# Filler TensorE matmuls added to the attention loop of a fused transformer-layer kernel

A Trainium2 kernel in raw Bass, reviewed for correctness before it was run.

## The reference

~~~python
import math
import jax, jax.numpy as jnp
from jax import lax
import numpy as np
D_MODEL = 1024
BATCH = 1
SEQ = 512
DEPTH = 1
SSM_CH = 16
D_SSM = 512
SSM_GROUPS = D_SSM // SSM_CH
SSM_STATE = 64
N_HEADS = 8
HEAD_DIM = 64
D_ATTN = N_HEADS * HEAD_DIM
D_MIX = D_SSM + D_ATTN
IDX_HEADS = 8
IDX_DIM = 64
TOPK_MAX = 256
Q_BLOCK = 128
D_FF = 2816
CONV_W = 3
ROPE_THETA = 10000.0
EPS = 1e-6
D_IN_PROJ = D_SSM + 3 * D_ATTN + IDX_HEADS * IDX_DIM + IDX_DIM + IDX_HEADS
kernel_name = "hymba_s5_dsa_convffn_adaln"
def _rmsnorm(x, g):
    xf = x.astype(jnp.float32)
    return xf * lax.rsqrt(jnp.mean(xf * xf, axis=-1, keepdims=True) + EPS) * g.astype(jnp.float32)
def _modulate(xn, shift, scale):
    return xn * (1.0 + scale[:, None, :].astype(jnp.float32)) + shift[:, None, :].astype(jnp.float32)
def _rope(x, pos):
    d = x.shape[-1]
    inv = ROPE_THETA ** (-jnp.arange(0, d, 2, dtype=jnp.float32) / d)
    ang = pos.astype(jnp.float32)[..., None] * inv
    cos = jnp.cos(ang)[:, :, None, :]
    sin = jnp.sin(ang)[:, :, None, :]
    xf = x.astype(jnp.float32)
    x1, x2 = xf[..., : d // 2], xf[..., d // 2:]
    return jnp.concatenate([x1 * cos - x2 * sin, x1 * sin + x2 * cos], axis=-1)
def _s5_mixer(u, log_dt, a_re, a_im, b_re, b_im, c_re, c_im, d_skip, w_glu, b_glu):
    bsz, L, _ = u.shape
    uf = u.astype(jnp.float32).reshape(bsz, L, SSM_GROUPS, SSM_CH)
    dt = jnp.exp(log_dt.astype(jnp.float32))[:, None]
    lr = a_re.astype(jnp.float32)
    li = a_im.astype(jnp.float32)
    mag = jnp.exp(lr * dt)
    lb_re = mag * jnp.cos(li * dt)
    lb_im = mag * jnp.sin(li * dt)
    den = lr * lr + li * li
    nr, ni = lb_re - 1.0, lb_im
    coef_re = (nr * lr + ni * li) / den
    coef_im = (ni * lr - nr * li) / den
    br = b_re.astype(jnp.float32)
    bi = b_im.astype(jnp.float32)
    bb_re = coef_re[..., None] * br - coef_im[..., None] * bi
    bb_im = coef_re[..., None] * bi + coef_im[..., None] * br
    bu_re = jnp.einsum('blgc,gpc->blgp', uf, bb_re)
    bu_im = jnp.einsum('blgc,gpc->blgp', uf, bb_im)
    a_re_t = jnp.broadcast_to(lb_re, bu_re.shape)
    a_im_t = jnp.broadcast_to(lb_im, bu_im.shape)
    def combine(e1, e2):
        a1r, a1i, b1r, b1i = e1
        a2r, a2i, b2r, b2i = e2
        return (a2r * a1r - a2i * a1i,
                a2r * a1i + a2i * a1r,
                a2r * b1r - a2i * b1i + b2r,
                a2r * b1i + a2i * b1r + b2i)
    _, _, xr, xi = lax.associative_scan(combine, (a_re_t, a_im_t, bu_re, bu_im), axis=1)
    y = (jnp.einsum('blgp,gcp->blgc', xr, c_re.astype(jnp.float32))
         - jnp.einsum('blgp,gcp->blgc', xi, c_im.astype(jnp.float32))
         + d_skip.astype(jnp.float32).reshape(SSM_GROUPS, SSM_CH) * uf)
    y = jax.nn.gelu(y.reshape(bsz, L, D_SSM))
    return y * jax.nn.sigmoid(y @ w_glu.astype(jnp.float32) + b_glu.astype(jnp.float32))
def _dsa_mixer(q, k, v, qi, ki, wi):
    bsz, L = q.shape[0], q.shape[1]
    topk = min(TOPK_MAX, L // 4)
    nblk = L // Q_BLOCK
    scale = 1.0 / math.sqrt(HEAD_DIM)
    key_pos = jnp.arange(L, dtype=jnp.int32)
    def to_blocks(t):
        t = t.reshape((bsz, nblk, Q_BLOCK) + t.shape[2:])
        return jnp.moveaxis(t, 1, 0)
    def one_block(args):
        qb, qib, wib, start = args
        qpos = start + jnp.arange(Q_BLOCK, dtype=jnp.int32)
        s_h = jnp.einsum('bthd,bsd->bths', qib, ki)
        s_idx = jnp.einsum('bths,bth->bts', jax.nn.relu(s_h), wib)
        causal = key_pos[None, :] <= qpos[:, None]
        s_idx = jnp.where(causal[None], s_idx, -jnp.inf)
        _, sel = lax.top_k(s_idx, topk)
        valid = sel <= qpos[None, :, None]
        kg = jax.vmap(lambda kk, ii: kk[ii])(k, sel)
        vg = jax.vmap(lambda vv, ii: vv[ii])(v, sel)
        logits = jnp.einsum('bthd,btkhd->bhtk', qb, kg) * scale
        logits = jnp.where(valid[:, None], logits, -jnp.inf)
        p = jax.nn.softmax(logits, axis=-1)
        return jnp.einsum('bhtk,btkhd->bthd', p, vg.astype(jnp.float32))
    starts = jnp.arange(nblk, dtype=jnp.int32) * Q_BLOCK
    out = lax.map(one_block, (to_blocks(q), to_blocks(qi), to_blocks(wi), starts))
    out = jnp.moveaxis(out, 0, 1)
    return out.reshape(bsz, L, D_ATTN)
def _causal_dwconv(h, w, b):
    L = h.shape[1]
    hp = jnp.pad(h, ((0, 0), (CONV_W - 1, 0), (0, 0)))
    out = b.astype(jnp.float32)
    for j in range(CONV_W):
        out = out + w[j].astype(jnp.float32) * hp[:, j:j + L, :]
    return out
def setup_inputs(seed: int = 0) -> dict:
    key = jax.random.key(seed)
    ks = jax.random.split(key, 32)
    f32 = jnp.float32
    nrm = lambda k, shape, s: (jax.random.normal(k, shape, f32) * s)
    Dp = DEPTH
    x = jax.random.normal(ks[0], (BATCH, SEQ, D_MODEL), f32)
    c = jax.random.normal(ks[1], (BATCH, D_MODEL), f32)
    positions = jnp.broadcast_to(jnp.arange(SEQ, dtype=jnp.int32), (BATCH, SEQ))
    w_ada = nrm(ks[2], (Dp, D_MODEL, 6 * D_MODEL), 0.5 * D_MODEL ** -0.5)
    b_ada = nrm(ks[3], (Dp, 6 * D_MODEL), 0.02)
    norm_mix = 1.0 + nrm(ks[4], (Dp, D_MODEL), 0.02)
    w_in = nrm(ks[5], (Dp, D_MODEL, D_IN_PROJ), D_MODEL ** -0.5)
    ssm_log_dt = jax.random.uniform(ks[6], (Dp, SSM_GROUPS), f32, math.log(1e-3), math.log(1e-1))
    ssm_a_re = -0.5 + nrm(ks[7], (Dp, SSM_GROUPS, SSM_STATE), 0.01)
    ssm_a_im = (math.pi * jnp.arange(SSM_STATE, dtype=f32))[None, None, :] + nrm(ks[8], (Dp, SSM_GROUPS, SSM_STATE), 0.01)
    ssm_b_re = nrm(ks[9], (Dp, SSM_GROUPS, SSM_STATE, SSM_CH), (2 * SSM_CH) ** -0.5)
    ssm_b_im = nrm(ks[10], (Dp, SSM_GROUPS, SSM_STATE, SSM_CH), (2 * SSM_CH) ** -0.5)
    ssm_c_re = nrm(ks[11], (Dp, SSM_GROUPS, SSM_CH, SSM_STATE), (2 * SSM_STATE) ** -0.5)
    ssm_c_im = nrm(ks[12], (Dp, SSM_GROUPS, SSM_CH, SSM_STATE), (2 * SSM_STATE) ** -0.5)
    ssm_d = nrm(ks[13], (Dp, D_SSM), 1.0)
    ssm_w_glu = nrm(ks[14], (Dp, D_SSM, D_SSM), D_SSM ** -0.5)
    ssm_b_glu = nrm(ks[15], (Dp, D_SSM), 0.01)
    q_norm = 1.0 + nrm(ks[16], (Dp, HEAD_DIM), 0.02)
    k_norm = 1.0 + nrm(ks[17], (Dp, HEAD_DIM), 0.02)
    out_norm_ssm = 1.0 + nrm(ks[18], (Dp, D_SSM), 0.02)
    out_norm_attn = 1.0 + nrm(ks[19], (Dp, D_ATTN), 0.02)
    w_out = nrm(ks[20], (Dp, D_MIX, D_MODEL), D_MIX ** -0.5)
    norm_ffn = 1.0 + nrm(ks[21], (Dp, D_MODEL), 0.02)
    w_up = nrm(ks[22], (Dp, D_MODEL, 2 * D_FF), D_MODEL ** -0.5)
    conv_w = nrm(ks[23], (Dp, CONV_W, 2 * D_FF), CONV_W ** -0.5)
    conv_b = nrm(ks[24], (Dp, 2 * D_FF), 0.01)
    w_down = nrm(ks[25], (Dp, D_FF, D_MODEL), D_FF ** -0.5)
    return {"x": x, "c": c, "positions": positions, "w_ada": w_ada, "b_ada": b_ada,
            "norm_mix": norm_mix, "w_in": w_in, "ssm_log_dt": ssm_log_dt,
            "ssm_a_re": ssm_a_re, "ssm_a_im": ssm_a_im, "ssm_b_re": ssm_b_re,
            "ssm_b_im": ssm_b_im, "ssm_c_re": ssm_c_re, "ssm_c_im": ssm_c_im,
            "ssm_d": ssm_d, "ssm_w_glu": ssm_w_glu, "ssm_b_glu": ssm_b_glu,
            "q_norm": q_norm, "k_norm": k_norm, "out_norm_ssm": out_norm_ssm,
            "out_norm_attn": out_norm_attn, "w_out": w_out, "norm_ffn": norm_ffn,
            "w_up": w_up, "conv_w": conv_w, "conv_b": conv_b, "w_down": w_down}
def reference(x, c, positions, w_ada, b_ada, norm_mix, w_in, ssm_log_dt, ssm_a_re, ssm_a_im,
              ssm_b_re, ssm_b_im, ssm_c_re, ssm_c_im, ssm_d, ssm_w_glu, ssm_b_glu,
              q_norm, k_norm, out_norm_ssm, out_norm_attn, w_out, norm_ffn, w_up,
              conv_w, conv_b, w_down):
    bsz, L, _ = x.shape
    h = x.astype(jnp.float32)
    cs = jax.nn.silu(c.astype(jnp.float32))
    for l in range(DEPTH):
        mod = cs @ w_ada[l].astype(jnp.float32) + b_ada[l].astype(jnp.float32)
        sh1, sc1, g1, sh2, sc2, g2 = jnp.split(mod, 6, axis=-1)
        hn = _modulate(_rmsnorm(h, norm_mix[l]), sh1, sc1)
        proj = hn @ w_in[l].astype(jnp.float32)
        o = 0
        u = proj[..., o:o + D_SSM]; o += D_SSM
        q = proj[..., o:o + D_ATTN].reshape(bsz, L, N_HEADS, HEAD_DIM); o += D_ATTN
        k = proj[..., o:o + D_ATTN].reshape(bsz, L, N_HEADS, HEAD_DIM); o += D_ATTN
        v = proj[..., o:o + D_ATTN].reshape(bsz, L, N_HEADS, HEAD_DIM); o += D_ATTN
        qi = proj[..., o:o + IDX_HEADS * IDX_DIM].reshape(bsz, L, IDX_HEADS, IDX_DIM); o += IDX_HEADS * IDX_DIM
        ki = proj[..., o:o + IDX_DIM]; o += IDX_DIM
        wi = proj[..., o:o + IDX_HEADS] * (IDX_HEADS ** -0.5 * IDX_DIM ** -0.5)
        y_ssm = _s5_mixer(u, ssm_log_dt[l], ssm_a_re[l], ssm_a_im[l], ssm_b_re[l], ssm_b_im[l],
                          ssm_c_re[l], ssm_c_im[l], ssm_d[l], ssm_w_glu[l], ssm_b_glu[l])
        qr = _rope(_rmsnorm(q, q_norm[l]), positions)
        kr = _rope(_rmsnorm(k, k_norm[l]), positions)
        qir = _rope(qi, positions)
        kir = _rope(ki[:, :, None, :], positions)[:, :, 0, :]
        y_attn = _dsa_mixer(qr, kr, v, qir, kir, wi)
        y_mix = jnp.concatenate([_rmsnorm(y_ssm, out_norm_ssm[l]),
                                 _rmsnorm(y_attn, out_norm_attn[l])], axis=-1)
        h = h + g1[:, None, :] * (y_mix @ w_out[l].astype(jnp.float32))
        hn2 = _modulate(_rmsnorm(h, norm_ffn[l]), sh2, sc2)
        up = _causal_dwconv(hn2 @ w_up[l].astype(jnp.float32), conv_w[l], conv_b[l])
        gate, val = up[..., :D_FF], up[..., D_FF:]
        h = h + g2[:, None, :] * ((jax.nn.gelu(gate) * val) @ w_down[l].astype(jnp.float32))
    return h.astype(x.dtype)
_drawn_inputs = setup_inputs
def setup_inputs(seed=0):
    import zlib
    import numpy as np
    out = dict(_drawn_inputs(seed))
    spreads = {}
    factors = {'norm_mix': 4.404,
     'ssm_log_dt': 34.856,
     'ssm_a_re': 64.0,
     'ssm_a_im': 28.48,
     'ssm_b_re': 45.456,
     'ssm_b_im': 41.576,
     'ssm_c_re': 43.912,
     'ssm_c_im': 40.712,
     'ssm_b_glu': 26.691,
     'q_norm': 8.0,
     'k_norm': 8.0,
     'out_norm_ssm': 25.488,
     'out_norm_attn': 25.868,
     'norm_ffn': 8.0,
     'conv_b': 32.126}
    for name, (base, spread) in spreads.items():
        noise = np.random.default_rng([zlib.crc32(name.encode()), seed]).standard_normal(out[name].shape)
        drawn = base * np.exp(spread * noise) if base else spread * noise
        out[name] = __import__('jax').numpy.asarray(drawn.astype(out[name].dtype))
    for name, factor in factors.items():
        out[name] = (out[name] * factor).astype(out[name].dtype)
    return out
~~~

## The kernel before

This version passed the check below.

Parts that the change does not touch are left out, as marked.

~~~python
import math
from contextlib import ExitStack
import numpy as np
import concourse.bass as bass
from concourse import mybir
F32 = mybir.dt.float32
F32R = mybir.dt.float32r
I32 = mybir.dt.int32
ALU = mybir.AluOpType
ACT = mybir.ActivationFunctionType
AX = mybir.AxisListType.X
P = 128
SEQ, D_MODEL = 512, 1024
TT, KD = SEQ // P, D_MODEL // P
HEADS, HD = 8, 64
HALF = HD // 2
CH, GROUPS, STATE = 16, 32, 64
GP = GROUPS // 2
GH = GP // 2
NG = 2 * GH
CHUNK = 8
NCH = SEQ // CHUNK
TOPK = min(256, SEQ // 4)
D_FF, CONV_W = 2816, 3
FT = D_FF // P
UPS = FT // 2
EPS = 1e-6
ARENA = 30120
UNIT = 2048
TAIL = HD + HEADS
ATT_SCALE = 1.0 / math.sqrt(HD)
WI_SCALE = HEADS ** -0.5 * HD ** -0.5
MAGIC = 12582912.0
RSQRT_GUESS = 1597463007.0
TAKEN = -3.4028234663852886e38
FUTURE = -3.0e38
MASK = -1.0e30
def parts(x, bits, n):
    out = []
    for _ in range(n - 1):
        e = math.frexp(x)[1] - bits
        out.append(math.ldexp(float(round(math.ldexp(x, -e))), e))
        x -= out[-1]
    return out + [float(np.float32(x))]
TWO_PI = parts(2 * math.pi, 8, 4)
LN2 = parts(math.log(2.0), 12, 2)
U_QI, U_K, U_Q, U_U, U_V, U_GLU, U_OUT = 0, 2, 4, 6, 8, 10, 11
U_UP = U_OUT + 4
U_DOWN = U_UP + 2 * UPS
UNITS = U_DOWN + FT // 2
ADA_ORDER = (0, 2, 1, 3)
ADA_DVE = (8, 6, 6, 5)
X_BANKS = (6, 7, 4)
COLS = {U_U: 0, U_Q: 512, U_K: 1024, U_V: 1536, U_QI: 2048}
ATT_UNITS = TT * HEADS
S5_AT = {0: ("values", 2, 0), 1: ("values", 3, 0), 2: ("V", 0, 0), 3: ("V", 0, 1), 4: ("V", 1, 0), 5: ("V", 1, 1),
         6: ("u", 0, 0), 7: ("lags", 0, 0), 10: ("lags", 1, 0), 11: ("states", 0, 0), 12: ("u", 1, 0), 13: ("states", 1, 0),
         14: ("y", 0, 0), 16: ("y", 1, 0), 18: ("g", 0, 0), 21: ("g", 1, 0),
         22: ("glu", 0, 0), 23: ("glu", 1, 0), 24: ("glu", 2, 0), 25: ("glu", 3, 0)}
GELU_AT = {17: 0, 20: 1}
ADA_STEPS = {n: 2 for n in range(24, 32)}
GATE2_AT = {1: (0, 1, 2), 2: (0,), 3: (0, 1, 2), 4: (0,)}
GATE2_SUM = 8
SQUARE_AT = {19: (0,), 20: (1,), 25: (4,), 26: (5,), 27: (6,), 28: (7, 2)}
ROUNDS = {**{i: 2 for i in (*range(8), *range(16, 24))}, **{i: 4 for i in range(8, 12)}}
def top_k_rounds(i):
    t = i // HEADS + 1
    return ((t,),) * ROUNDS.get(i, 0), ((t,) if i < 24 and i % HEADS == 7 else ())
OUT_BANK = ((4, 6, 7, 5), (0, 1, 2, 3))
LOGITS = 3
LO_DVE = U_GLU
def layer(nc, x, c, positions, w_ada, b_ada, norm_mix, w_in, ssm_log_dt, ssm_a_re, ssm_a_im, ssm_b_re,
          ssm_b_im, ssm_c_re, ssm_c_im, ssm_d, ssm_w_glu, ssm_b_glu, q_norm, k_norm, out_norm_ssm,
          out_norm_attn, w_out, norm_ffn, w_up, conv_w, conv_b, w_down, inv_freq, out):
    u_dram = nc.dram_tensor("u_dram", (SEQ, 512), F32, kind="Internal").ap()
    y_dram = nc.dram_tensor("y_dram", (SEQ, 512), F32, kind="Internal").ap()
    lag_dram = nc.dram_tensor("lag_dram", (CH, GROUPS, 2 * CHUNK - 1, CH), F32, kind="Internal").ap()
    with ExitStack() as ctx:
        def sb(name, shape, dt=F32, stack=ctx):
            return stack.enter_context(nc.sbuf_tensor(name, shape, dt))
        def sem(name):
            return ctx.enter_context(nc.semaphore(name))
        bank = [ctx.enter_context(nc.psum_tensor(f"bank{i}", [P, 512], F32)) for i in range(8)]
        xh = sb("xh", [P, TT, D_MODEL])
        w_raw = sb("w_raw", [P, 2, UNIT])
        w_hi = sb("w_hi", [P, 2, UNIT], F32R)
        w_lo = sb("w_lo", [P, 2, UNIT], F32R)
        ident = sb("ident", [P, P])
        ones = sb("ones", [P, P])
        vec_cols = sb("vec_cols", [P, 296])
        c_col = sb("c_col", [P, 3, KD])
        mod_cols = sb("mod_cols", [P, 6, KD])
        mod_pre = sb("mod_pre", [P, 2, KD])
        silu_c = c_col[:, 1, :]
        scale1, shift1, gate1, shift2, scale2, gate2 = (mod_cols[:, i, :] for i in range(6))
        wi = sb("wi", [P, TT, HEADS])
        stat = sb("stat", [P, 640])
        up32 = sb("up32", [P, 2, 512])
        act_in = ExitStack()
        act_hi = sb("act_hi", [P, KD, SEQ], F32R, act_in)
        act_lo = sb("act_lo", [P, KD, SEQ], F32R, act_in)
        act_in.close()
        s5_mem = sb("s5_mem", [P, 8192])
        mixer = ExitStack()
        arena = sb("arena", [P, ARENA], stack=mixer)
        def cut(a, *shape):
            n = math.prod(shape)
            assert a + n <= ARENA
            v = arena[:, a:a + n]
            names = "abcd"[:len(shape)]
            if len(shape) == 1:
                return v
            return v.rearrange(f"p ({' '.join(names)}) -> p {' '.join(names)}",
                               **{k: s for k, s in zip(names, shape)})
        KEYS = [P * (t + 1) for t in range(TT)]
        KEYS_AT = [sum(KEYS[:t]) for t in range(TT)]
        q_t, k_t = cut(0, 4, SEQ), cut(2048, 4, SEQ)
        v_tok = cut(4096, TT, 512)
        y_attn, y_ssm = cut(6144, TT, 512), cut(8192, TT, 512)
        pre, rot, rot_q = cut(12800, TT, 512), cut(14848, TT, 512), cut(10240, TT, 512)
        tmp = cut(16896, 512)
        ki_rot = cut(17408, 512)
        score = [cut(19880 + KEYS_AT[t], KEYS[t]) for t in range(TT)]
        bias = [cut(21160, P)] + score[1:]
        rope = cut(22440, 6, TT, HD)
        vec_rows = cut(18432, 4, P)
        tail_t = cut(17408, 512)[0:TAIL]
        ki_w = cut(19616, TT, TAIL)
        d_eye = cut(25000, GP, CH)[0:2 * CH]
        b_glu_row = cut(25512, 512)[0:1]
        square_at = [up32[:].rearrange("p a n -> p (a n)"), cut(18944, D_MODEL)]
        ada_first = cut(0, 4, KD, 512)
        ada_first_acc = cut(16384, 4, 512)
        halves = [[cut(a, 2, D_MODEL) for a in (26024, 28072)],
                  [s5_mem[:, a:a + 2048].rearrange("p (k n) -> p k n", k=2) for a in (2048, 6144)],
                  [cut(a, 2, D_MODEL) for a in (0, 2048)], [cut(a, 2, D_MODEL) for a in (4096, 14336)]]
        ada_late = [halves[i] for i in (0, 1, 0, 1, 2, 3)]
        gate2_w = [cut(3072, 4, D_MODEL), cut(7168, 4, D_MODEL)]
        gate1_row, gate2_row = cut(13056, D_MODEL), cut(26024, D_MODEL)
        ada_late_acc = [cut(a, D_MODEL) for a in (12032, 21288, 22440, 25000)]
        logit = cut(10240, LOGITS, 512)
        prob, prob_t = cut(14336, 2, 512), cut(15360, 2, 512)
        lag_w = [cut(16384, 2, GH, CHUNK + 1, CH), cut(12032, 2, GH, CHUNK + 1, CH)]
        turn = cut(8192, 2, GP, NCH)
        s5_b, s5_c = cut(21288, 2, GP, CH), cut(21800, 2, GP, CH)
        power = cut(19072, 2, CHUNK + 1, GP)
        power_neg = cut(22312, CHUNK, GP)
        power_back = cut(19360, 2, CHUNK, GP)
        s5_bb = cut(22440, 2, GP, CH)
        bb_part = [cut(18432, GP, CH), cut(25256, GP, CH)]
        vt_part = up32[:].rearrange("p a n -> p (a n)")
        pre_q = cut(26024, TT, 512)
        squared = cut(28072, TT, 512)
        turn_part = [cut(17408, 512), cut(17920, 512)]
        s5_p = cut(18688, 24, GP)
        scan_r = cut(23464, GH, NCH)
        s5_v = [s5_mem[:, a:a + 2048].rearrange("p (g r n) -> p g r n", g=GH, r=2) for a in (0, 2048)]
        s5_vt = [cut(a, 2, GH, CHUNK, CH) for a in (26024, 28072)]
        s5_m = [cut(a, NG, P) for a in (26024, 28072)]
        s5_u = [v.rearrange("p (g n) -> p g n", g=NG) for v in (s5_mem[:, 4096:5120], up32[:].rearrange("p a n -> p (a n)"))]
        s5_z = [cut(21288, 512), cut(22952, 512)]
        lags = [cut(a, GH, CHUNK, CH)[0:2 * CH] for a in (26024, 28072)]
        c_rows = xh[:, 0:2, :].rearrange("p t n -> p (t n)")[:, 0:1024].rearrange(
            "p (r a q n) -> p r a q n", r=2, a=4, q=2)
        s5_x = [s5_mem[:, a:a + 1024].rearrange("p (r g c) -> p r g c", r=2, g=GH) for a in (5120, 6144)]
        bb_diag = cut(23976, 2, GP, 2 * CH)
        s5_t = s5_mem[:, 7168:8192].rearrange("p (r n) -> p r n", r=2)
        square_to = [cut(a, 512) for a in (18688, 19200)]
        chunk_rows = xh[0:NCH, :, :].rearrange("c a n -> c (a n)")
        chunk_in = chunk_rows.rearrange("c (i n) -> c i n", i=CHUNK)
        group_in = xh[NCH:2 * NCH, :, :].rearrange("c a n -> c (a n)").rearrange("c (g m) -> c g m", g=GROUPS)
        hn = cut(16384, TT, D_MODEL)
        h_square_to = [cut(a, 512) for a in (28072, 28584)]
        mixer.close()
        index_at = ExitStack()
        sb("before_lo", [P, 6144], stack=index_at)
        qi_lo = sb("qi_lo", [P, 4, SEQ], F32R, index_at)
        sb("before_hi", [P, 10240 - 8192], stack=index_at)
        qi_hi = sb("qi_hi", [P, 4, SEQ], F32R, index_at)
        ki_hi = sb("ki_hi", [P, SEQ], F32R, index_at)
        index_at.close()
        tail_at = ExitStack()
        tail_hi = sb("tail_hi", [P, KD, TAIL], F32R, tail_at)
        tail_lo = sb("tail_lo", [P, KD, TAIL], F32R, tail_at)
        tail_at.close()
        tail_raw = cut(2 * KD * TAIL, KD, TAIL)
        late_index = ExitStack()
        ki_lo = sb("ki_lo", [P, SEQ], F32R, late_index)
        late_index.close()
        ff_hi = sb("ff_hi", [P, FT, SEQ], F32R)
        ff_lo = sb("ff_lo", [P, FT, SEQ], F32R)
        conv = sb("conv", [P, 4, SEQ])
        ss_x, rstd_x = stat[:, 0:4], stat[:, 4:8]
        ss_qk, rstd_qk = stat[:, 8:72], stat[:, 72:136]
        top8 = [stat[:, 136:144], stat[:, 600:608]]
        neg_max = stat[:, 144:176]
        psum_p = stat[:, 176:208]
        q_scale = stat[:, 208:240]
        ss_y, rstd_y = stat[:, 240:248], stat[:, 248:256]
        work = stat[:, 256:384]
        ss_h, rstd_h = stat[:, 384:392], stat[:, 424:428]
        rinv = stat[:, 392:424]
        pos_f = stat[:, 424:428]
        pos_i = stat[:, 428:432].bitcast(I32)
        inv_bc = stat[:, 432:464]
        gq_bc, gk_bc = stat[:, 464:528], stat[:, 528:592]
        dt_rows = stat[:, 592:594]
        C_BADA, C_NMIX, C_NFFN, C_NSSM, C_NATT, C_W0, C_W1, C_W2, C_CB, C_ARE, C_AIM, C_LDT = (
            0, 48, 56, 64, 68, 72, 116, 160, 204, 248, 264, 280)
        S = {n: sem(n) for n in (
            "ident_ready", "ones_ready", "rows_loaded", "dt_spread", "vec_t", "c_loaded", "pos_loaded",
            "bc_loaded", "x_loaded", "ss_x_ready", "rstd_x_ready", "xn_ready", "tanh_c", "silu_ready",
            "angle_ready", "sin_ready", "ada_first_loaded0", "ada_first_loaded1", "ada_first_loaded2",
            "ada_first_loaded3", "ada_acc_ready", "ada_acc_pool", "mod_ready", "mod1_ready", "x_t_ready",
            "x_t_read", "act_in_ready", "raw_loaded0", "raw_loaded1", "hi_ready", "lo_ready", "weights_used",
            "tail_read", "tail_t", "tail_t_read", "proj_ready", "proj_read", "rot_ready", "k_rotated", "k_scaled", "turned_ready",
            "turned_read", "u_stored", "ada_next_loaded0", "ada_next_loaded1", "ada_used", "ada_sum_ready",
            "ss_qk_ready", "sq_used", "score_mm", "relu_ready", "relu_used", "future_set", "logit_mm",
            "logit_ready", "prob_ready", "prob_turned", "prob_t_ready", "pv_done", "y_attn_ready", "u_loaded",
# ... lines 220 to 378 left out
        def _(pool):
            G = nc.gpsimd
# ... lines 381 to 388 left out
            nc.gpsimd.memset(s5_mem[:, 0:2048], 0.0).then_inc(S["zero_ready"], 1)
            link(nc.gpsimd.memset(ident[:], 0.0))
            nc.gpsimd.affine_select(out=ident[:], in_=ident[:], compare_op=ALU.not_equal, fill=1.0, base=0,
                                    pattern=[[-1, P]], channel_multiplier=1).then_inc(S["ident_ready"], 1)
            nc.gpsimd.memset(ones[:], 1.0).then_inc(S["ones_ready"], 1)
# ... lines 394 to 504 left out
            def s5_diagonals():
                mask = s5_p[0:2 * CH, 2]
                pool.wait_ge(S["d_loaded"], 32)
                pool.wait_ge(S["s5_bb_ready"], 1)
                link(G.tensor_tensor(mask, ident[0:2 * CH, 0:CH], ident[0:2 * CH, CH:2 * CH], ALU.add))
                for q in range(2):
                    hp = slice(64 * q, 64 * q + 64)
# ... lines 512 to 548 left out
        def _(act):
# ... lines 550 to 562 left out
            rows = lambda v, n: v.rearrange("(a p) -> a p", a=n)
            act.dma_start(pos_i, positions[0].rearrange("(a p) -> p a", p=P), allow_slow_non_contiguous=True
                          ).then_inc(S["pos_loaded"], 16)
            load(inv_bc, inv_freq[0].partition_broadcast(P), "pos_loaded")
# ... lines 567 to 622 left out
            def turned_keys(t):
                act.wait_ge(S["turned_ready"], 5 + t + 1)
                nc.scalar.activation(k_t[:, :, t * P:(t + 1) * P],
                                     bank[4 + (5 + t) % 2][:].rearrange("p (g t) -> p g t", g=4), ACT.Copy
                                     ).then_inc(S["turned_read"], 1)
# ... lines 628 to 892 left out
        def _(dve):
            V = nc.vector
# ... lines 895 to 1345 left out
        def _(pe):
            T = nc.tensor
# ... lines 1348 to 1351 left out
            def flip(dst, src, n=P, at=0):
                return T.matmul(dst, src, ident[at:at + n, at:at + n], is_transpose=True, start=True, stop=True)
            def over_partitions(dst, acc):
                for i in range(4):
                    ins = T.matmul(dst[:, i:i + 1], acc[:, i * P:(i + 1) * P], ones[:, 0:1], start=True, stop=True)
                return ins
            pe.wait_ge(S["ident_ready"], 1)
# ... lines 1359 to 1473 left out
            def score_pair(pair):
# ... lines 1475 to 1482 left out
                a, b = (bank[4 + (2 * pair + i) % 4][:, ks] for i in range(2))
                T.matmul(a, qi_hi[up, g, ts], ki_hi[up, ks], start=True, stop=False)
                T.matmul(b, qi_hi[down, g, ts], ki_hi[down, ks], start=True, stop=False)
                T.matmul(a, qi_hi[up, g, ts], ki_lo[up, ks], start=False, stop=False)
                T.matmul(b, qi_hi[down, g, ts], ki_lo[down, ks], start=False, stop=False)
                T.matmul(a, qi_lo[up, g, ts], ki_hi[up, ks], start=False, stop=True).then_inc(S["score_mm"], 1)
                T.matmul(b, qi_lo[down, g, ts], ki_hi[down, ks], start=False, stop=True).then_inc(S["score_mm"], 1)
            first_project()
            tail()
# ... lines 1492 to 1507 left out
                    ins = mm3(dst, act_hi[:, k, ts], act_lo[:, k, ts], v_hi[kh][:, i, :], v_lo[kh][:, i, :],
                              k == 0, k == KD - 1)
                return ins
            pe.wait_ge(S["lo_ready"], U_V + 1)
            values_product(bank[6][:], 0, 0)
            turn_head(3, "k_scaled", 0)
            values_product(bank[7][:], 1, 0)
            turn_head(0, "rot_ready", 5, rot_q)
            pe.wait_ge(S["lo_ready"], U_V + 2)
            for t in range(2):
                values_product(bank[6 + t][:], t, 1).then_inc(S["v_mm"], 1)
                turn_head(t + 1, "rot_ready", 5, rot_q)
            turn_head(3, "rot_ready", 5, rot_q)
            def logits(i):
                t, h = i // HEADS, i % HEADS
                hp = slice(64 * (h % 2), 64 * (h % 2) + 64)
                if i >= 2:
                    pe.wait_ge(S["logit_ready"], i - 1)
                T.matmul(bank[i % 2][:, 0:KEYS[t]], q_t[hp, h // 2, t * P:(t + 1) * P], k_t[hp, h // 2, 0:KEYS[t]],
                         start=True, stop=True).then_inc(S["logit_mm"], 1)
            def turn_probs(i):
                t = i // HEADS
                pe.wait_ge(S["prob_ready"], i + 1)
                if i >= 2:
                    pe.wait_ge(S["prob_t_ready"], i - 1)
                for s in range(t + 1):
                    ins = flip(bank[2 + i % 2][:, s * P:(s + 1) * P], prob[:, i % 2, s * P:(s + 1) * P])
                ins.then_inc(S["prob_turned"], 1)
            def values(i):
                t, h = i // HEADS, i % HEADS
                pe.wait_ge(S["prob_t_ready"], i + 1)
                if h == 0:
                    pe.wait_ge(S["proj_read"], 16 + t + 1)
                if h == 0 and t >= 2:
                    pe.wait_ge(S["y_attn_ready"], t - 1)
                for s in range(t + 1):
                    ins = T.matmul(bank[4 + t % 2][:, h * HD:(h + 1) * HD], prob_t[:, i % 2, s * P:(s + 1) * P],
                                   v_tok[:, s, h * HD:(h + 1) * HD], start=(s == 0), stop=(s == t))
                ins.then_inc(S["pv_done"], 1)
            def s5(stage, half, part):
                b0 = 4 * half
                if stage == "g":
                    pe.wait_ge(S["gelu_ready"], half + 1)
                    pe.wait_ge(*((S["y_read"], 4), (S["glu_in"], 2))[half])
                    for k in (2 * half, 2 * half + 1):
                        for t in range(TT):
                            ins = flip(bank[6 + k % 2][:, t * P:(t + 1) * P], y_ssm[:, t, k * P:(k + 1) * P])
                        ins.then_inc(S["g_t"], 1)
                    return
                if stage == "glu":
                    t = half
                    if t == 0:
                        pe.wait_ge(S["lo_ready"], U_GLU + 1)
                        pe.wait_ge(S["glu_in"], 4)
                        pe.wait_ge(S["b_rows_loaded"], 16)
                    elif t >= 2:
                        pe.wait_ge(S["tanh_z"], t - 1)
                    wh, wl = unit_view(w_hi, U_GLU, 4, 512), unit_view(w_lo, U_GLU, 4, 512)
                    ts = slice(t * P, (t + 1) * P)
                    T.matmul(bank[6 + t % 2][:], ones[0:1, :], b_glu_row, start=True, stop=False)
                    for k in range(4):
                        ins = mm3(bank[6 + t % 2][:], act_hi[:, k, ts], act_lo[:, k, ts], wh[:, k, :], wl[:, k, :],
                                  False, k == 3)
                    ins.then_inc(S["glu_mm" if t < TT - 1 else "weights_used"], 1)
                    return
                if stage == "values":
                    t = half
                    pe.wait_ge(S["proj_read"], 16 + t - 1)
                    for kh in range(2):
                        ins = values_product(bank[4 + t][:], t, kh)
                        if t == 3:
                            ins.then_inc(S["weights_used"], 1)
                        elif kh:
                            ins.then_inc(S["v_mm"], 1)
                    return
                if stage == "V":
                    if part:
                        pe.wait_ge(S["v_ready"], b0 + 2)
                    else:
                        pe.wait_ge(S["vt_ready"], half + 1)
                        if half:
                            pe.wait_ge(S["v_ready"], 4)
                        else:
                            pe.wait_ge(S["proj_read"], 20)
                    for g in range(4 * part, 4 * part + 4):
                        for r in range(2):
                            ins = flip(bank[6 + g % 4 // 2][:, ((g % 2) * 2 + r) * P:((g % 2) * 2 + r + 1) * P],
                                       s5_vt[half][:, r, g].rearrange("p j h -> p (j h)"))
                        if g % 2:
                            ins.then_inc(S["v_t"], 1)
                elif stage == "u":
                    pe.wait_ge(S["u_grouped"], 2)
                    pe.wait_ge(S["v_ready"], 8)
                    if half:
                        pe.wait_ge(S["state_read"], 1)
                    for g in range(NG):
                        ins = flip(bank[6 + g // 8][:, (g % 8) * NCH:(g % 8 + 1) * NCH], group_in[:, NG * half + g, :],
                                   NCH, NCH)
                        if g % 8 == 7:
                            ins.then_inc(S["u_t"], 1)
                elif stage == "states":
                    pe.wait_ge(S["u_t_read"], 2 * half + 2)
                    if half == 0:
                        pe.wait_ge(S["lags_ready"], 4)
                    for g in range(NG):
                        hp = slice(64 * (g % 2), 64 * (g % 2) + 64)
                        for r in range(2):
                            ins = T.matmul(bank[6 + r][hp, (g // 2) * NCH:(g // 2 + 1) * NCH],
                                           s5_v[half][:, g // 2, r, hp], s5_u[half][:, g, :], start=True, stop=True)
                    ins.then_inc(S["state_mm"], 1)
                elif stage == "lags":
                    pe.wait_ge(S["lag_w_ready"], half + 1)
                    pe.wait_ge(S["bb_ready"], 1)
                    pe.wait_ge(*((S["u_t_read"], 2), (S["lags_ready"], 2))[half])
                    for g in range(GH):
                        for r in range(2):
                            ins = T.matmul(bank[6 + g // 4][0:2 * CH, (g % 4) * P:(g % 4 + 1) * P],
                                           bb_diag[:, r, GH * half + g, :],
                                           lag_w[half][:, r, g, 0:CHUNK, :].rearrange("p l h -> p (l h)"),
                                           start=(r == 0), stop=(r == 1))
                        if g % 4 == 3:
                            ins.then_inc(S["lag_mm"], 1)
                else:
                    pe.wait_ge(S["lags_ready"], 2 * half + 2)
                    pe.wait_ge(S["m_loaded"], 16 * CHUNK * (half + 1))
                    pe.wait_ge(S["s5_state"], half + 1)
                    if half:
                        pe.wait_ge(S["y_read"], 2)
                    else:
                        pe.wait_ge(S["state_read"], 2)
                    for g in range(GH):
                        o = bank[6 + g // 4][:, (g % 4) * P:(g % 4 + 1) * P]
                        for q in range(2):
                            T.matmul(o[NCH * q:NCH * (q + 1)], s5_u[half][:, 2 * g + q, :], s5_m[half][:, 2 * g + q, :],
                                     start=True, stop=False)
                        for r in range(2):
                            for q in range(2):
                                hp = slice(64 * q, 64 * q + 64)
                                ins = T.matmul(o[hp], s5_x[half][hp, r, g, :],
                                               lag_w[half][hp, r, g, 1:, :].rearrange("p l h -> p (l h)"),
                                               start=False, stop=(r == 1))
                        if g % 4 == 3:
                            ins.then_inc(S["y_mm"], 1)
            pe.wait_ge(S["proj_read"], 16)
            pe.wait_ge(S["turned_read"], 13)
            def mix(k, b):
                y = y_ssm if k < 4 else y_attn
                for t in range(TT):
                    ins = flip(bank[b][:, t * P:(t + 1) * P], y[:, t, (k % 4) * P:(k % 4 + 1) * P])
                ins.then_inc(S["mix_t"], 1)
            for i in range(0, ATT_UNITS + 4, 2):
                if i < ATT_UNITS:
                    logits(i)
                    logits(i + 1)
                for j in (i - 2, i - 1):
                    if j in S5_AT:
                        s5(*S5_AT[j])
                    if 0 <= j < ATT_UNITS:
                        turn_probs(j)
                    if 0 <= j - 1 < ATT_UNITS:
                        values(j - 1)
            pe.wait_ge(S["ada_used"], 2)
            for nb in range(2):
                ins = T.matmul(bank[nb][:], ones[:], ada_late_acc[0][:, 512 * nb:512 * nb + 512], start=True, stop=True)
            ins.then_inc(S["gate1_sum"], 1)
            pe.wait_ge(S["tanh_z"], 4)
            pe.wait_ge(S["yn_ready"], 4)
            mix(0, 6)
            mix(1, 7)
            for k in (2, 3):
                pe.wait_ge(S["mix_in"], k - 1)
                mix(k, 6 + k % 2)
            def out_product(n, t):
                wh, wl = unit_view(w_hi, U_OUT + n, 4, 512), unit_view(w_lo, U_OUT + n, 4, 512)
                ts = slice(t * P, (t + 1) * P)
                nb, kh = n // 2, n % 2
                for i in range(4):
                    k = 4 * kh + i
                    if nb == 0:
                        pe.wait_ge(S["mix_in"], k + 1)
                    ins = mm3(bank[OUT_BANK[nb][t]][:], act_hi[:, k, ts], act_lo[:, k, ts], wh[:, i, :], wl[:, i, :],
                              k == 0, k == KD - 1)
                if t == TT - 1:
                    ins.then_inc(S["weights_used"], 1)
                elif kh:
                    ins.then_inc(S["out_mm"], 1)
            pe.wait_ge(S["y_attn_ready"], 3)
            pe.wait_ge(S["lo_ready"], U_OUT + 1)
            out_product(0, 0)
            out_product(0, 1)
            pe.wait_ge(S["yn_ready"], 8)
            mix(4, 2)
            mix(5, 3)
            out_product(0, 2)
            for k in (6, 7):
                pe.wait_ge(S["mix_in"], k - 1)
                mix(k, 2 + k % 2)
            out_product(0, 3)
            for n in (1, 2, 3):
                pe.wait_ge(S["lo_ready"], U_OUT + n + 1)
                if n == 2:
                    pe.wait_ge(S["gate1_read"], 2)
                for t in range(TT):
                    if n >= 2 and t == TT - 1:
                        pe.wait_ge(S["ada_used"], 2 * n)
                        pe.wait_ge(S["h_ready"], 1)
                        for i in (2 * n - 4, 2 * n - 3):
                            ins = over_partitions(bank[4][:, 4 * i:4 * i + 4],
                                                  ada_late_acc[1 + i // 2][:, 512 * (i % 2):512 * (i % 2) + 512])
                        if n == 3:
                            ins.then_inc(S["ada_sum_ready"], 1)
                    out_product(n, t)
            def turn_hn(k):
                if k >= 3:
                    pe.wait_ge(S["hn_read"], k - 2)
                for t in range(3):
                    ins = flip(bank[5 + k % 3][:, t * P:(t + 1) * P], hn[:, t, k * P:(k + 1) * P])
                ins.then_inc(S["hn_t"], 1)
            def turn_last_hn(half):
                for k in range(4 * half, 4 * half + 4):
                    ins = flip(bank[4 + half][:, k % 4 * P:(k % 4 + 1) * P], hn[:, 3, k * P:(k + 1) * P])
                ins.then_inc(S["hn_last_t"], 1)
            def up_first():
                early, last = slice(0, 3 * P), slice(3 * P, SEQ)
                def product(q, k, cols):
                    wh, wl = (unit_view(w, U_UP + k // 4, 4, 512)[:, k % 4, q * P:(q + 1) * P] for w in (w_hi, w_lo))
                    return mm3(bank[q][:, cols], wh, wl, act_hi[:, k, cols], act_lo[:, k, cols], k == 0, k == KD - 1)
                pe.wait_ge(S["hn_even"], 2)
                pe.wait_ge(S["hn_ready"], 1)
                for k in range(3):
                    turn_hn(k)
                pe.wait_ge(S["h_ready"], 8)
                for k in range(KD):
                    pe.wait_ge(S["lo_ready"], U_UP + k // 4 + 1)
                    pe.wait_ge(S["mlp_in"], k + 1)
                    for q in range(4):
                        product(q, k, early)
                    if k + 3 < KD:
                        turn_hn(k + 3)
                    if k == 4:
                        pe.wait_ge(S["hn_ready"], 2)
                        turn_last_hn(0)
                    if k == 6:
                        pe.wait_ge(S["hn_read"], 7)
                        turn_last_hn(1)
                for k in range(KD):
                    pe.wait_ge(S["mlp_in"], KD + k + 1)
                    for q in range(4):
                        ins = product(q, k, last)
                        if k == KD - 1 and q < 3:
                            ins.then_inc(S["up_mm"], 1)
                    if k % 4 == 3:
                        ins.then_inc(S["weights_used"], 1)
            def up(j):
                for kh in range(2):
                    pe.wait_ge(S["lo_ready"], j * 2 + (U_UP + kh + 1))
                    wh, wl = unit_view(w_hi, U_UP + kh, 4, 512), unit_view(w_lo, U_UP + kh, 4, 512)
                    for q in range(4):
                        qs = slice(q * P, (q + 1) * P)
                        if kh == 0:
                            pe.wait_ge(S["conv_ready"], j * 4 + (q - 3))
                        for i in range(4):
                            k = 4 * kh + i
                            ins = mm3(bank[q][:], wh[:, i, qs], wl[:, i, qs], act_hi[:, k, :], act_lo[:, k, :],
                                      k == 0, k == KD - 1)
                        if q == 3:
                            ins.then_inc(S["weights_used"], 1)
                        elif kh == 1:
                            ins.then_inc(S["up_mm"], 1)
            up_first()
            with pe.Fori(1, GATE2_SUM) as j:
                up(j)
            pe.wait_ge(S["ada_used"], 8)
            for i in range(2):
                ins = T.matmul(bank[6 + i][:], ones[:], ada_late_acc[3][:, 512 * i:512 * i + 512], start=True, stop=True)
            ins.then_inc(S["ada_sum_ready"], 1)
            with pe.Fori(GATE2_SUM, UPS) as j:
                up(j)
            def down_weights(slot):
                return (w[:, slot, :].rearrange("p (k n) -> p k n", k=2) for w in (w_hi, w_lo))
            def down(slot, k0, first):
                wh, wl = down_weights(slot)
                for i in range(2):
                    for t in (2, 3, 0, 1) if first else range(TT):
                        ts = slice(t * P, (t + 1) * P)
                        fh, fl = ff_hi[:, k0 + i, ts], ff_lo[:, k0 + i, ts]
                        if first and i == 0 and t == 3:
                            pe.wait_ge(S["gate2_ready"], 2)
                        if first and i == 0 and t == 0:
                            pe.wait_ge(S["conv_ready"], 4 * UPS)
                        for nb in range(2):
                            ns = slice(512 * nb, 512 * nb + 512)
                            ins = mm3(bank[2 * t + nb][:], fh, fl, wh[:, i, ns], wl[:, i, ns], first and i == 0, False)
                ins.then_inc(S["weights_used"], 1)
            pe.wait_ge(S["ff_lo_ready"], 2)
            pe.wait_ge(S["lo_ready"], U_DOWN + 1)
            down(slot(U_DOWN), 0, True)
            for n in range(1, FT // 2 - 1):
                pe.wait_ge(S["ff_lo_ready"], 2 * n + 2)
                pe.wait_ge(S["lo_ready"], U_DOWN + n + 1)
                down(slot(U_DOWN + n), 2 * n, False)
            pe.wait_ge(S["ff_lo_ready"], FT)
            pe.wait_ge(S["lo_ready"], UNITS)
# ... lines 1811 to 1819 left out
INPUTS = ["x", "c", "positions", "w_ada", "b_ada", "norm_mix", "w_in", "ssm_log_dt", "ssm_a_re", "ssm_a_im",
          "ssm_b_re", "ssm_b_im", "ssm_c_re", "ssm_c_im", "ssm_d", "ssm_w_glu", "ssm_b_glu", "q_norm", "k_norm",
          "out_norm_ssm", "out_norm_attn", "w_out", "norm_ffn", "w_up", "conv_w", "conv_b", "w_down"]
def kernel(**inputs):
# ... lines 1824 to 1829 left out
    for name, a in given:
        a = np.ascontiguousarray(a)
        arrays[f"in_{name}"] = a
        args.append(nc.dram_tensor(f"in_{name}", a.shape, mybir.dt.from_np(a.dtype), kind="ExternalInput").ap())
    out = nc.dram_tensor("out", (1, SEQ, D_MODEL), F32, kind="ExternalOutput").ap()
# ... lines 1835 to 1838 left out
~~~

## The change

The attention loop leaves TensorE waiting while other engines do softmax, top-k and S5 work, and an idle array drops to half clock. The change issues one extra full-width fp32 matmul at the head of selected loop trips (`KEEP_BUSY`), before the logits of that trip. It multiplies `ident` by a slice of `k_t` into one of the two banks used for turned probabilities. Nothing is meant to read the result, and the next transpose into that bank overwrites the columns that its copy reads.

~~~diff
--- before.py
+++ after.py
@@ -65,8 +65,9 @@
 ROUNDS = {**{i: 2 for i in (*range(8), *range(16, 24))}, **{i: 4 for i in range(8, 12)}}
 def top_k_rounds(i):
     t = i // HEADS + 1
     return ((t,),) * ROUNDS.get(i, 0), ((t,) if i < 24 and i % HEADS == 7 else ())
+KEEP_BUSY = (*range(8, 24, 2), 28, 30)
 OUT_BANK = ((4, 6, 7, 5), (0, 1, 2, 3))
 LOGITS = 3
 LO_DVE = U_GLU
 def layer(nc, x, c, positions, w_ada, b_ada, norm_mix, w_in, ssm_log_dt, ssm_a_re, ssm_a_im, ssm_b_re,
@@ -1654,10 +1655,14 @@
                 y = y_ssm if k < 4 else y_attn
                 for t in range(TT):
                     ins = flip(bank[b][:, t * P:(t + 1) * P], y[:, t, (k % 4) * P:(k % 4 + 1) * P])
                 ins.then_inc(S["mix_t"], 1)
+            def keep_busy(i):
+                T.matmul(bank[2 + (i + 1) % 2][:], ident[:], k_t[:, 0, :], start=True, stop=True)
             for i in range(0, ATT_UNITS + 4, 2):
                 if i < ATT_UNITS:
+                    if i in KEEP_BUSY:
+                        keep_busy(i)
                     logits(i)
                     logits(i + 1)
                 for j in (i - 2, i - 1):
                     if j in S5_AT:
~~~

## The check

The check is the build for the chip, then a run in the instruction-level simulator with its race detector on. The run must end, and the outputs must be finite and agree with the reference within bounds. The ways it can end:

A. it passes
B. a data race: two accesses to the same memory (SBUF, PSUM or DRAM) that nothing orders, a PSUM bank conflict among them
C. a semaphore race: a wait that different increments can meet, or an increment or clear that is not ordered with a wait and can change what the wait sees
D. deadlock or hang: instructions wait on each other for ever, whether the build finds the cycle, the simulator stops, or the run times out
E. NaN or inf turns up in an output or on the way
F. wrong values: finite, but they differ from the reference by more than the check allows
G. a read of memory that was never written or still holds another tile's data, or an access out of bounds
H. the build refuses the kernel: no space, an operand or instruction that the hardware rules do not allow, or a check of the builder such as low-precision accumulation
I. the chip stops the program with an error

## The review, before the run

The change adds one TensorE write and no semaphore, so the questions are which bank it hits, who last used that bank, and what TensorE has already waited for.

**Bank.** Every entry of `KEEP_BUSY` (8, 10, …, 22, 28, 30) is even, so `bank[2 + (i + 1) % 2]` is always bank 3. In the loop, bank 3 holds the turned probabilities of the odd units: `turn_probs` writes `bank[2 + i % 2]`. Another engine copies them to `prob_t` and raises `prob_ready`'s successor, `prob_t_ready`, once per unit. The copy itself is in the omitted lines. Its protocol shows in the waits: `prob_t_ready >= i + 1` before `values(i)`, and `prob_t_ready >= i - 1` before `turn_probs(i)` reuses the bank of unit i-2.

**Order on TensorE (least trust here).** Trip i runs `logits(i)`, `logits(i+1)`, then for j = i-2 and i-1 `turn_probs(j)` and `values(j-1)`. The trip before therefore ends with `turn_probs(i-4)`, `values(i-5)`, `turn_probs(i-3)`, `values(i-4)`. With i even, unit i-3 is odd and sits in bank 3. The last wait TensorE executes is that of `values(i-4)`: `prob_t_ready >= i-3`. This covers units 0 to i-4. The read of unit i-3 would need `prob_t_ready >= i-2`, which TensorE first waits for in `values(i-3)`, later in trip i.

With numbers for i = 8:
- Trip 6 ends with `turn_probs(4)` to bank 2, `values(3)` (wait 4), `turn_probs(5)` to bank 3, and `values(4)` (wait 5).
- `keep_busy(8)` then writes all 512 columns of bank 3.
- The copy of unit 5 out of bank 3 makes `prob_t_ready` 6, and TensorE has only seen 5.

No other wait closes this. An `s5` stage at j = i-3 runs before `turn_probs(i-3)`, so it cannot order that unit's read. The h == 0 waits inside `values(i-4)` are on `proj_read` and on `y_attn_ready` of an earlier token tile. The `logit_ready` wait is inside `logits(i)`, after the filler.

The filler is thus unordered with the read of bank 3. It is a TensorE write against a read in the same bank and quadrants, which the Trainium skill's PSUM page describes as a collision that the hardware does not arbitrate. If the matmul wins, the copy takes key data instead of probabilities, and `values(5)` is wrong too. The other bank, `bank[2 + i % 2]`, would have been covered: it held unit i-4, whose read `values(i-4)` has just waited for.

**Write after write on bank 3.** The filler follows `turn_probs(i-3)` and precedes `turn_probs(i-1)` on the same in-order engine. Transposes there use `start=True`, so no accumulation inherits the filler's values or written-bits.

**Operands.** `ident` is ready from the start. `k_t[:, 0, :]` is complete: the loop is entered after `turned_read >= 13`, which covers the four key tiles and the four query tiles. Later overlays of that arena range follow the final logits, which come after `keep_busy(30)`.

**Rules.** A 128x128 fp32 stationary operand with 512 fp32 output columns fills exactly one bank. There are no new dtypes or allocations.

**Semaphores.** There is no increment and no wait, so counts are unchanged and no new cycle can form.

**Other users of bank 3.** The S5 stages in the loop use banks 6 and 7. `mix(5, 3)` and the output products come after the loop.

The race exists on every listed trip whatever the timings. The detector should report it before the wrong numbers reach the comparison.

Chances: A 3%, B 92%, C 1%, D 0.5%, E 0.5%, F 2%, G 0.5%, H 0.3%, I 0.2%.

Forecast: B

## The result

The version failed with a data race.

~~~text
PsumBankConflict: PSUM bank conflict (core 0): Activation READ(bank3) and the earlier PE WRITE(bank3) both use PSUM bank 3, partitions 0-31, and nothing orders them: the earlier instruction is PE instruction #772 and engine Activation is only synchronized with PE instructions through #770. Two engines may not access one 2048-byte PSUM bank within the same 32-partition quadrant at the same time, reads included and whether or not their bytes overlap (here partitions 0-127 on PE and 0-127 on Activation): the bank is one single-ported RAM per partition and the hardware does not arbitrate. On trn2 the NEFF runs to completion and NRT reports TRAINIUM_NC_ERROR_TYPE_PSUM_COLLISION (NRT_EXEC_COMPLETED_WITH_ERR, code 1004), a colliding read can return corrupted data and a colliding Activation or DVE write is mostly dropped; measured for every pairing of a PE write, an Activation read or write and a DVE read or write in one block, clean across quadrants and across banks. Order the two with a semaphore wait, or put them on different banks. (neuron-cc's scheduler fences such pairs, in a pass concourse does not run; Tile serializes the accesses to each PSUM bank.)
Prior Instruction I-3952 :  PE Matmult out=[dt.float32@bank3_set:[[512, 128], [1, 512]]] in=[dt.float32@arena_set+2048:[[30120, 128], [1, 512]], dt.float32@ident_set:[[128, 128], [1, 128]]] start_tensor_calc=True stop_tensor_calc=True tile_size=(128, 128) tile_position=(0, 0) 
Current Instruction I-892 : ACT Activation wait:S[pv_done]>=4 out=[dt.float32@arena_set+15872:[[30120, 128], [1, 128]]] in=[dt.float32@bank3_set:[[512, 128], [1, 128]], 0, 1, 0] func=ActivationFunctionType.Copy  update:S[prob_t_ready]++1
~~~

## The repair

A later version passed the same check. Against the failing version:

~~~diff
--- before.py
+++ after.py
@@ -1651,19 +1651,19 @@
                             ins.then_inc(S["y_mm"], 1)
             pe.wait_ge(S["proj_read"], 16)
             pe.wait_ge(S["turned_read"], 13)
             def mix(k, b):
                 y = y_ssm if k < 4 else y_attn
                 for t in range(TT):
                     ins = flip(bank[b][:, t * P:(t + 1) * P], y[:, t, (k % 4) * P:(k % 4 + 1) * P])
                 ins.then_inc(S["mix_t"], 1)
             def keep_busy(i):
-                T.matmul(bank[2 + (i + 1) % 2][:], ident[:], k_t[:, 0, :], start=True, stop=True)
+                T.matmul(bank[2 + i % 2][:], ident[:], k_t[:, 0, :], start=True, stop=True)
             for i in range(0, ATT_UNITS + 4, 2):
                 if i < ATT_UNITS:
                     if i in KEEP_BUSY:
                         keep_busy(i)
                     logits(i)
                     logits(i + 1)
                 for j in (i - 2, i - 1):
                     if j in S5_AT:
                         s5(*S5_AT[j])
~~~

## Why

**The fault.** The faulty line is `T.matmul(bank[2 + (i + 1) % 2][:], ident[:], k_t[:, 0, :], start=True, stop=True)`, issued at the head of a trip. All trips in `KEEP_BUSY` are even, so the target is always bank 3. That bank also holds the turned probabilities of odd units, because `turn_probs` writes `bank[2 + i % 2]`.

**Order of events in trip 8, the first listed.** Trip 6 ends on TensorE in this order:
- `turn_probs(4)` writes bank 2.
- `values(3)` waits for `prob_t_ready` 4.
- The S5 stage `("V", 1, 1)` for j = 5 runs.
- `turn_probs(5)` writes bank 3 with one transpose and raises `prob_turned`.
- `values(4)` waits for `prob_t_ready` 5 and issues one matmul.

Then `keep_busy(8)` writes all of bank 3. ScalarE's copy of unit 5 out of bank 3 is the sixth increment of `prob_t_ready`. TensorE has only waited for five. It first waits for six in `values(5)`, later in trip 8. Nothing in the other direction helps either: the copy waits for the transpose, not for the filler.

**The message agrees.** The current instruction is a Copy from `bank3_set`, 128 columns wide, which fits token tile 0 (units 0 to 7). It writes `arena_set+15872`, which is 15360 + 512, the second slot of `prob_t`, so the unit is odd. Its `wait:S[pv_done]>=4` fits unit 5: that slot was last read by `values(3)`, the fourth increment of `pv_done`. ScalarE's own wait formula is in omitted lines, so this part is inferred.

The earlier instruction reads `arena_set+2048`, where `k_t` starts, and `ident_set`, and writes 512 columns. It is the filler. With token tile 0, `turn_probs(5)` is one transpose, `values(4)` one matmul, and the filler follows. That is the gap of two between #770, through which ScalarE is synchronized, and #772.

The tool saw the PE write first and the read second. In that order the copy would take key data in place of unit 5's probabilities. The run stopped before any output was compared, so the resulting values are not shown.

**The repair.** Its only changed line replaces `(i + 1) % 2` by `i % 2`, which moves the filler to bank 2 on every listed trip. The last user of bank 2 was unit i-4. `values(i-4)`, the last thing TensorE did in the trip before, waits for `prob_t_ready` i-3, which is the copy of unit i-4. For trip 8 that is a wait for 5, met by the copy of unit 4.

The next use of bank 2 is `turn_probs(i-2)`. It follows the filler on TensorE with `start=True`, and raises `prob_turned`; ScalarE's wait on it before it reads is in omitted lines, and the passing run bears it out. So both sides of the filler are ordered by synchronisation that was already there. This cures the fault and does not merely quiet the check. The rest of the change (`KEEP_BUSY`, the call, the operands) stays as it was in the version that passed.

**Not settled.** Whether the filler raises the array's clock or shortens the kernel is not shown.

## On a chip

It would do harm on a chip whenever the two accesses meet: the Trainium skill's PSUM page says a TensorE write and a ScalarE read in one bank and quadrant at once raise an error and can return corrupted data, with no arbitration. If the filler finished before the copy began there would be no collision, but the copy would take key data as probabilities; that second case rests on the code and was not run.

## The review in hindsight

The review named the line, the bank and the mechanism. The deciding step was to lay out the tail of the preceding trip and compare wait values: "The last wait TensorE executes is that of `values(i-4)`: `prob_t_ready >= i-3`", set against the i-2 that the read of unit i-3 needs. Its example for trip 8 is the case the tool reported, and its remark that the other bank "would have been covered" is the repair.

One safe line is thinner than it reads. "Later overlays of that arena range follow the final logits" has no quoted line behind it, and the loads that reuse the range are in omitted lines. The passing repair, which keeps the same operand, bears it out.

## What to carry to other kernels

A matmul whose result nobody reads is still a write to its PSUM bank, and it needs the same ordering against the bank's last reader as a useful one. When an instruction is added at the head of a software-pipelined trip, list the last users of each alternating bank. Then compare the highest semaphore value the engine has already waited for with the value that reader will raise. With two alternating banks one index may be covered by an existing wait while the other is one unit short.
